# A change to a kernel

A Trainium2 kernel in raw Bass. Each change is traced through the code before it is run; then its result is given, and at the end why.

## The inputs

From the reference program:

~~~python
D_MODEL = 1024
BATCH = 1
SEQ = 2048
DEPTH = 1
CTX_LEN = 256
GRID_W = 64
SSD_HEADS = 8
SSD_HEAD_DIM = 64
SSD_WIDTH = SSD_HEADS * SSD_HEAD_DIM
SSD_GROUPS = 2
SSD_STATE = 64
SSD_CONV = 5
SSD_CHUNK = 128
SSD_XBC = SSD_WIDTH + 2 * SSD_GROUPS * SSD_STATE
DT_MIN = 0.001
DT_MAX = 0.1
GLA_HEADS = 4
GLA_KEY_DIM = 64
GLA_VAL_DIM = 128
GLA_QK = GLA_HEADS * GLA_KEY_DIM
GLA_WIDTH = GLA_HEADS * GLA_VAL_DIM
GLA_GATE_RANK = 16
GLA_GATE_NORM = 16.0
GLA_CHUNK = 64
MIX_WIDTH = SSD_WIDTH + GLA_WIDTH
IN_DIM = SSD_WIDTH + SSD_XBC + SSD_HEADS + 2 * GLA_QK + 2 * GLA_WIDTH + GLA_GATE_RANK
N_EXPERTS = 32
N_EXPERT_GROUPS = 8
EXPERTS_PER_GROUP = N_EXPERTS // N_EXPERT_GROUPS
TOP_K = 2
EXPERT_FF = 512
MOE_BLOCK = 128
NORM_EPS = 1e-6
kernel_name = 'hybrid_ssd_gla_moe_prefix_dit'
~~~

The reference program's inputs, by name, type and shape:

~~~text
x: float32 [1, 2048, 1024]
c: float32 [1, 1024]
ctx: float32 [1, 256, 1024]
c_ctx: float32 [1024]
w_mod: float32 [1, 1024, 6144]
b_mod: float32 [1, 6144]
norm1_g: float32 [1, 1024]
norm2_g: float32 [1, 1024]
w_in: float32 [1, 1024, 2840]
conv_w: float32 [1, 5, 768]
conv_b: float32 [1, 768]
dt_bias_f: float32 [1, 8]
dt_bias_b: float32 [1, 8]
a_log_f: float32 [1, 8]
a_log_b: float32 [1, 8]
d_skip: float32 [1, 8]
ssd_norm_g: float32 [1, 512]
gk_up_f: float32 [1, 16, 256]
gk_bias_f: float32 [1, 256]
gk_up_b: float32 [1, 16, 256]
gk_bias_b: float32 [1, 256]
gla_norm_g: float32 [1, 128]
w_out: float32 [1, 1024, 1024]
w_router: float32 [1024, 32]
router_bias: float32 [32]
w_gate: float32 [1, 32, 1024, 512]
w_up: float32 [1, 32, 1024, 512]
w_down: float32 [1, 32, 512, 1024]
final_norm_g: float32 [1024]
~~~

## The kernel

This version passes the check below. Parts that the changes do not touch are left out, as marked.

~~~python
from contextlib import ExitStack
import concourse.bass as bass
from concourse import mybir
ALU = mybir.AluOpType
ACT = mybir.ActivationFunctionType
F32 = mybir.dt.float32
I32 = mybir.dt.int32
AX = mybir.AxisListType.X
P = 128
D = 1024
KT = D // P
SEQ = 2048
CTX = 256
GRP = 256
LAT_GROUPS = SEQ // GRP
TILES = (SEQ + CTX) // P
CT = CTX // P
LT = SEQ // P
SH, SP_, SN = 8, 64, 64
SW = SH * SP_
# ... lines 21 to 34 left out
NE, NG, EG = 32, 8, 4
# ... lines 36 to 40 left out
R_N1, R_N2 = 2 * KT, 3 * KT
R_BM = 4 * KT
# ... lines 43 to 53 left out
T_LEN = T_GO + GW
F_TILES = 6
def hold(eng, sem, value, held):
    eng.wait_ge(sem, value)
    eng.sem_inc(held, 1)
class Names:
# ... lines 60 to 62 left out
    def __call__(self, name):
        self.made.append(self.nc.alloc_semaphore(f"{self.prefix}_{name}"))
# ... lines 65 to 68 left out
def build(nc, A, out, debug=()):
# ... lines 70 to 72 left out
    tok_rec = scratch("tok_rec", (TILES, P, T_LEN))
    feat_rec = scratch("feat_rec", (TILES, P, F_TILES * P))
# ... lines 75 to 79 left out
    with ExitStack() as top:
        def keep(name, shape, dt=F32):
            return top.enter_context(nc.sbuf_tensor(name, shape, dt))
        C = {n: keep(n, [P, P]) for n in ("ident", "ones", "gt", "lt", "gt_bd", "lt_bd")}
# ... lines 84 to 87 left out
        mod = keep("mod", [P, 6 * KT, 2])
        C["mod"] = mod
        C["cols"] = keep("cols", [P, N_ROWS])
# ... lines 91 to 93 left out
        }
        constants(nc, C)
# ... lines 96 to 103 stand in the diff
        scan_states(nc, A, C, tok_rec, 0, fwd_state)
        if "stop2" in debug:
            return
        mixer(nc, A, C, route, tok_rec, feat_rec, back_state, fwd_state, x_mid, h_rows)
        if "stop3" in debug:
            return
        with ExitStack() as ctx:
            weights = [ctx.enter_context(nc.sbuf_tensor(n, [P, 2, KT * FF], F32)) for n in ("w_gates", "w_ups", "w_downs")]
            names = Names(nc, ctx, "wts")
            loaded = [names(f"{n}_loaded") for n in ("gates", "ups", "downs")]
# ... lines 114 to 116 left out
def constants(nc, C):
    with ExitStack() as ctx:
        sem = Names(nc, ctx, "cst")
        block = ctx.enter_context(nc.Block())
# ... lines 121 to 123 left out
        def _(pool):
            n = 0
            for name in ("ident", "le_bd", "ge_bd", "gt_bd", "lt_bd"):
                pool.memset(C[name][:, :], 1.0 if name != "ident" else 0.0).then_inc(made, 1)
# ... lines 128 to 145 left out
                pool.memset(C[name + "_bd"][0:H, H:P], 0.0).then_inc(cut, 1)
                pool.memset(C[name + "_bd"][H:P, 0:H], 0.0).then_inc(cut, 1)
# ... lines 148 to 172 stand in the diff
        def _(sp):
            for at, n, src in ((R_C, KT, A["c"].rearrange("b (k p) -> (b k) p", p=P)),
                               (R_CC, KT, A["c_ctx"].rearrange("(k p) -> k p", p=P)),
                               (R_N1, KT, A["norm1_g"].rearrange("l (k p) -> (l k) p", p=P)),
                               (R_N2, KT, A["norm2_g"].rearrange("l (k p) -> (l k) p", p=P)),
                               (R_BM, 6 * KT, A["b_mod"].rearrange("l (k p) -> (l k) p", p=P)),
                               (R_CW, TAPS * 6, A["conv_w"].rearrange("l t (k p) -> (l t k) p", p=P)),
                               (R_CB, 6, A["conv_b"].rearrange("l (k p) -> (l k) p", p=P)),
# ... lines 181 to 196 stand in the diff
        def _(pe):
# ... lines 198 to 238 stand in the diff
    tok_g = tok_rec.rearrange("(g s) p f -> g p s f", s=2)
    feat_g = feat_rec.rearrange("(g s) p (n c) -> g s p n c", s=2, c=P)
    NF = 10
    col = [O_XBC + i * P for i in range(6)] + [O_Q, O_Q + P, O_K, O_K + P]
    with ExitStack() as ctx:
        sem = Names(nc, ctx, "prj")
        def sb(name, shape, dt=F32):
            return ctx.enter_context(nc.sbuf_tensor(name, shape, dt))
        def ps(name, shape):
# ... lines 248 to 254 stand in the diff
        tm = [sb(f"tm{b}", [P, 2, T_LEN]) for b in range(2)]
        soft = [sb(f"soft{b}", [P, 528]) for b in range(2)]
# ... lines 257 to 260 left out
        cols = C["cols"]
        ss = sb("ss", [P, 2, 2])
        rstd = sb("rstd", [P, 2])
        mhalf = sb("mhalf", [P, 2])
        pt = [ps(f"pt{b}", [P, 512]) for b in range(2)]
# ... lines 266 to 272 stand in the diff
        feat_ps, u_done, qk_done, conv_done, silu_done = (
            sem(n) for n in ("feat_product", "u_done", "qk_done", "conv_done", "silu_done"))
        tok_ps, tok_done = sem("tok_product"), sem("tok_done")
        small_ps, small_done, gk_ps, gk_done, g_ps, abs_done, exp_done, ln_done, min_done, g_done = (
            sem(n) for n in ("small_product", "small_copied", "gk_transposed", "gk_copied", "g_product",
                             "abs_done", "exp_done", "ln_done", "min_done", "g_done"))
        back_ps, back_done = sem("back_transposed"), sem("back_copied")
# ... lines 280 to 297 stand in the diff
            sp.dma_start(dtb[:, SH:2 * SH], A["dt_bias_b"]).then_inc(small_loaded, 16)
            sp.dma_start(up[0:RANK, 0:GQK], A["gk_up_f"][0]).then_inc(small_loaded, 16)
# ... lines 300 to 306 stand in the diff
                    sp.dma_start(feat_g[it][s], fm[:, 4:10, s * P:(s + 1) * P]).then_inc(feat_stored, 16)
                sp.wait_ge(tok_done, 2 if is_ctx else 2 + it * 6)
                sp.wait_ge(g_done, it * 2 + 2)
                sp.wait_ge(back_done, it * 4 + 4)
                if is_ctx:
# ... lines 312 to 317 stand in the diff
            sp.wait_ge(stored[1], 16 * (LAT_GROUPS // 2 + 1))
        @block.scalar
# ... lines 320 to 332 stand in the diff
            def body(it, use, buf, is_ctx, after):
                for n in range(5):
                    act.wait_ge(feat_ps, it * 5 + (n + 1))
                    if n < 3:
                        if n == 0 and not is_ctx:
                            act.wait_ge(conv_done, it)
                        act.activation(u_raw[:, 2 * n:2 * n + 2, :], pf[(n) % 2][:, :, :], ACT.Copy).then_inc(u_done, 1)
                    else:
                        if n == 3 and not is_ctx:
# ... lines 342 to 346 left out
                act.activation(fm[:, 0:6, :], fm[:, 0:6, :], ACT.Silu).then_inc(silu_done, 1)
# ... lines 348 to 352 left out
                for s in range(2):
                    for part in ("v",) if is_ctx else ("z", "g", "v"):
                        act.wait_ge(tok_ps, base + (n + 1))
                        if n == 0 and not is_ctx:
                            act.wait_ge(stored[buf], use * 16 + 16 * buf)
                        o = {"z": T_Z, "g": T_GO, "v": T_V}[part]
                        act.activation(tm[buf][:, s, o:o + 512], pz[n % 2][:, :],
                                       ACT.Copy if part == "v" else ACT.Silu).then_inc(tok_done, 1)
                        n += 1
                for s in range(2):
# ... lines 363 to 368 stand in the diff
                    act.wait_ge(abs_done, it * 4 + 2 * s + 2)
                    act.activation(soft[s][:, :], soft[s][:, :], ACT.Exp, scale=-1.0).then_inc(exp_done, 1)
                for s in range(2):
                    act.wait_ge(exp_done, it * 2 + (s + 1))
                    act.activation(soft[s][:, :], soft[s][:, :], ACT.Ln, bias=1.0).then_inc(ln_done, 1)
            act.sem_inc(stored[1], 16)
            steps(act, head, body)
        @block.gpsimd
        def _(pool):
            pool.memset(mhalf[:, :], -0.5).then_inc(const_done, 1)
            pool.memset(gkT[:, :, :], 1.0).then_inc(const_done, 1)
            pool.wait_ge(const_done, 2)
            def head(it, use, buf, is_ctx):
                if not is_ctx:
                    hold(pool, x_free, it, pool_held)
                pool.dma_start(xg[:, :, :], ctx_d if is_ctx else x_d[it - 1]).then_inc(x_loaded, 16)
                pool.wait_ge(ss_done, it + 1)
                if not is_ctx:
                    pool.wait_ge(xn_done, it)
                pool.tensor_tensor(rstd[:, :], ss[:, :, 0], ss[:, :, 1], ALU.add).then_inc(rstd_done, 1)
                hold(pool, rstd_done, it * 3 + 1, pool_held)
                pool.tensor_scalar(rstd[:, :], rstd[:, :], 1.0 / D, EPS, ALU.mult, ALU.add).then_inc(rstd_done, 1)
                pool.wait_ge(rstd_done, it * 3 + 2)
                pool.tensor_tensor(rstd[:, :], rstd[:, :], mhalf[:, :], ALU.pow).then_inc(rstd_done, 1)
            def body(it, use, buf, is_ctx, after):
                if after is not None:
                    head(*after)
            steps(pool, head, body)
        @block.tensor
        def _(pe):
            pe.wait_ge(wsm_done, 2)
            pe.wait_ge(const_done, 2)
            pe.wait_ge(small_loaded, 16 * 6)
            def turned(it, use, buf, is_ctx, rounds):
# ... lines 403 to 415 left out
            def body(it, use, buf, is_ctx, after):
                pe.wait_ge(ht_done, it * 4 + 4)
                h = hT[buf]
                for n in range(5):
                    if n >= 2 or not is_ctx:
# ... lines 421 to 425 left out
                    for f in range(2):
                        for k in range(KT):
                            c0 = col[2 * n + f]
# ... lines 429 to 434 stand in the diff
                for s in range(2):
                    for k in range(KT):
                        pe.matmul(psm[:, s * 32:s * 32 + 32], h[:, k, s * P:(s + 1) * P], w_small[:, k, :],
                                  start=(k == 0), stop=False)
                    mm = pe.matmul(psm[:, s * 32:s * 32 + 16], C["ones"][0:1, :], dtb[0:1, :], start=False, stop=True)
                mm.then_inc(small_ps, 1)
                n = 0
                base = 0 if is_ctx else 2 + (it - 1) * 6
                for s in range(2):
                    for part in ("v",) if is_ctx else ("z", "g", "v"):
                        if n >= 2:
                            pe.wait_ge(tok_done, base + (n - 1))
                        elif n == 0 and not is_ctx:
                            pe.wait_ge(min_done, it * 4)
                            pe.wait_ge(abs_done, it * 4)
                        o = {"z": O_Z, "g": O_G, "v": O_V}[part]
# ... lines 451 to 453 left out
                        mm.then_inc(tok_ps, 1)
                        n += 1
# ... lines 456 to 461 stand in the diff
                mm.then_inc(gk_ps, 1)
                pe.wait_ge(gk_done, it + 1)
# ... lines 464 to 466 left out
                pe.wait_ge(silu_done, it + 1)
                pe.wait_ge(qk_done, it * 2 + 2)
                for s in range(2):
                    for half in range(2):
# ... lines 471 to 473 left out
                        elif after is not None:
                            pe.wait_ge(ht_done, it * 4 + 8)
                        else:
                            pe.wait_ge(ht_done, it * 4 + 4)
                        tiles = (0, 1, 2, 3) if half == 0 else (4, 8, 9)
# ... lines 479 to 484 stand in the diff
            dve.wait_ge(w_loaded, 16 * KT)
            for j in range(2):
                dve.tensor_copy(w_small[:, :, 8 * j:8 * j + 8], w[:, :, O_DT:O_DT + 8])
            dve.tensor_copy(w_small[:, :, 16:32], w[:, :, O_GK:O_GK + 16]).then_inc(wsm_done, 2)
            dve.wait_ge(small_loaded, 16 * 6)
            def head(it, use, buf, is_ctx):
                dve.wait_ge(rstd_done, it * 3 + 3)
                for s in range(2):
                    i = dve.tensor_scalar(xg[:, s, :], xg[:, s, :], rstd[:, s:s + 1], None, ALU.mult)
                i.then_inc(xn_done, 1)
                who = 1 if is_ctx else 0
                for q in range(4):
# ... lines 497 to 502 left out
                    if q == 3:
                        dve.sem_inc(x_free, 1)
            def body(it, use, buf, is_ctx, after):
# ... lines 506 to 525 left out
                if not is_ctx:
                    dve.wait_ge(abs_done, it * 4)
                    dve.wait_ge(min_done, it * 4)
# ... lines 529 to 534 stand in the diff
                if not is_ctx:
                    dve.wait_ge(stored[buf], use * 16 + (0 if buf == 0 else 16))
                for s in range(2):
# ... lines 538 to 549 left out
                for s in range(2):
                    dve.wait_ge(ln_done, it * 2 + (s + 1))
                    dve.wait_ge(min_done, it * 4 + 4)
                    dve.scalar_tensor_tensor(out=t[:, s, T_GF:T_GF + 512], in0=soft[s][:, 0:512], scalar=-1 / 16.0,
# ... lines 554 to 560 stand in the diff
    _, past, _, past_bd = direction(C, d)
    g0 = T_GF + d * GQK
    pe.matmul(small[:, 0:GQK], past_bd[:, :], rec[:, g0:g0 + GQK], start=True, stop=True)
    pe.matmul(small[:, 256:264], past[:, :], dta, start=True, stop=True)
    for g in range(2):
        pe.matmul(small[64 * g:64 * g + 64, 264:268], C["ones"][:, 0:64], dta[:, 4 * g:4 * g + 4], start=True, stop=True)
    for pair in range(2):
        mm = pe.matmul(small[:, 268 + 2 * pair:270 + 2 * pair], rec[:, g0 + P * pair:g0 + P * (pair + 1)],
# ... lines 569 to 572 left out
        self.it = c if r is None else r * 4 + c
# ... lines 574 to 578 left out
def scan_states(nc, A, C, tok_rec, d, state_out):
    first, second = (1, 0) if d else (0, 1)
    LAST = TILES if d else CT
    with ExitStack() as ctx:
        sem = Names(nc, ctx, f"sc{d}")
        def sb(name, shape, dt=F32):
            return ctx.enter_context(nc.sbuf_tensor(f"{name}_s{d}", shape, dt))
        def ps(name, shape):
            return ctx.enter_context(nc.psum_tensor(f"{name}_s{d}", shape, F32))
# ... lines 588 to 593 left out
        small, p_ssd = ([ps(f"{n}{b}", [P, 512]) for b in range(2)] for n in ("small", "p_ssd"))
        p_gla = [[ps(f"p_gla{c}{b}", [P, 2, P]) for c in range(2)] for b in range(2)]
        sp_held = sem("sp_held")
        loaded = [sem(f"rec{b}_loaded") for b in range(4)]
# ... lines 598 to 602 left out
        block = ctx.enter_context(nc.Block())
        a_d = A["a_log_b" if d else "a_log_f"]
        def rounds(eng, *parts):
            def static(i):
                for n, f in parts:
                    if 0 <= i + n < LAST:
                        f(Turn(i + n))
# ... lines 610 to 619 left out
        def _(sp):
            sp.dma_start(nega[:, :], a_d.to_broadcast([P, SH])).then_inc(a_loaded, 16)
            for b in range(4):
                sp.sem_inc(saved[b], 16)
            def load(t):
# ... lines 625 to 627 left out
                sp.dma_start(rec[t.b4][:, :], tok_rec[at][:, 0:T_Z]).then_inc(loaded[t.b4], 16)
# ... lines 629 to 642 left out
        def _(act):
            act.wait_ge(a_loaded, 16)
            act.activation(nega[:, :], nega[:, :], ACT.Exp).then_inc(a_exp, 1)
            def exponentials(t):
                act.wait_ge(small_ps, t.it + 1)
                if t.least >= 4:
                    act.wait_ge(next_done, t.it - 3)
                act.activation(ex[t.b4][:, :], small[t.b2][:, 0:272], ACT.Exp).then_inc(ex_done, 1)
            rounds(act, (2, exponentials))
        @block.tensor
        def _(pe):
            def sums(t):
                pe.wait_ge(dta_done, t.it + 1)
                if t.least >= 2:
                    pe.wait_ge(ex_done, t.it - 1)
                state_products(pe, C, d, rec[t.b4], dta[t.b2][:, :], small[t.b2]).then_inc(small_ps, 1)
            def products(t):
                pe.wait_ge(scaled, t.it + 1)
                pe.wait_ge(kend_done, t.it + 1)
                if t.least >= 2:
                    pe.wait_ge(next_done, t.it - 1)
                state_matmuls(pe, rec[t.b4], xw[t.b2], kend[t.b2], p_ssd[t.b2], p_gla[t.b2]).then_inc(states_ps, 1)
            rounds(pe, (0, products), (2, sums))
        @block.vector
        def _(dve):
# ... lines 668 to 675 left out
            def log_decays(t):
                dve.wait_ge(loaded[t.b4], t.use4 * 16 + 16)
# ... lines 678 to 680 left out
            def weighted(t):
# ... lines 682 to 687 left out
                dve.tensor_tensor(xw[t.b2][:, :].rearrange("p (h c) -> p h c", h=SH),
                                  rec[t.b4][:, 0:SW].rearrange("p (h c) -> p h c", h=SH),
                                  wend[t.b2][:, :].unsqueeze(2).to_broadcast([P, SH, SP_]), ALU.mult).then_inc(scaled, 1)
# ... lines 691 to 709 left out
def update_states(dve, it, ex, p_ssd, p_gla, now, nxt, first, second, decayed, mid_done, next_done):
# ... lines 711 to 718 left out
    dve.tensor_tensor(n, h, ex[:, 264:268].unsqueeze(2).to_broadcast([P, 4, SP_]), ALU.mult).then_inc(decayed, 1)
# ... lines 720 to 729 left out
        self.it, self.use, self.buf, self.later, self.reused = it, use, buf, later, reused
def pipeline(eng, ahead, front, output, tail):
    def at(n):
        return Step(n, n // 2, n % 2, n >= 1, n >= 2) if 0 <= n < LT else None
    def turn(done, before, now, after):
# ... lines 735 to 750 left out
def mixer(nc, A, C, route, tok_rec, feat_rec, back_state, fwd_state, x_mid, h_rows):
    mod, ident = C["mod"], C["ident"]
# ... lines 753 to 759 left out
    with ExitStack() as ctx:
        sem = Names(nc, ctx, "mix")
        def sb(name, shape, dt=F32):
            return ctx.enter_context(nc.sbuf_tensor(f"{name}_m", shape, dt))
        def ps(name, shape):
            return ctx.enter_context(nc.psum_tensor(f"{name}_m", shape, F32))
# ... lines 766 to 782 left out
        yi, y, junk = sb("yi", [P, 2, SW]), sb("y", [P, SW]), sb("junk", [P, D])
# ... lines 784 to 789 left out
        small, py = ps("small", [P, 512]), ps("py", [P, 512])
# ... lines 791 to 793 left out
        rec_loaded, x_loaded = [sem(f"rec{b}_loaded") for b in range(2)], [sem(f"x{b}_loaded") for b in range(2)]
# ... lines 795 to 805 left out
        pool_held = sem("pool_held")
# ... lines 807 to 810 left out
        block = ctx.enter_context(nc.Block())
# ... lines 812 to 821 left out
        def _(sp):
# ... lines 823 to 825 left out
            sp.dma_start(nega[:, 0:SH], A["a_log_f"].to_broadcast([P, SH])).then_inc(setup, 16)
            sp.dma_start(nega[:, SH:], A["a_log_b"].to_broadcast([P, SH])).then_inc(setup, 16)
            sp.dma_start(skip[:, :], A["d_skip"].to_broadcast([P, SH])).then_inc(setup, 16)
            sp.dma_start(st[0][:, :, :].rearrange("p a b -> p (a b)"), fwd_state[0]).then_inc(setup, 16)
            def ahead(s):
                if s.reused:
                    sp.wait_ge(mix_done, s.it - 1)
                sp.dma_start(rec[s.buf][:, :], tok_rec[s.it + CT]).then_inc(rec_loaded[s.buf], 16)
                sp.dma_start(feat[s.buf][:, :, :].rearrange("p a b -> p (a b)"), feat_rec[s.it + CT]).then_inc(rec_loaded[s.buf], 16)
# ... lines 835 to 842 left out
        def _(pool):
            pool.sem_inc(x_buf_free, 1)
# ... lines 845 to 872 left out
            def stream_norm(s):
# ... lines 874 to 877 left out
                pool.tensor_scalar(rsx[:, :], ssx[:, :], 1.0 / D, EPS, ALU.mult, ALU.add).then_inc(rx_step, 1)
                pool.wait_ge(rx_step, it + 1)
                pool.tensor_tensor(rsx[:, :], rsx[:, :], mhalf[:, 0:1], ALU.pow).then_inc(rx_done, 1)
                if s.later:
# ... lines 882 to 884 left out
                    pool.sem_inc(x_buf_free, 1)
# ... lines 886 to 924 left out
        def _(act):
            act.wait_ge(setup, 16 * (KT + 5))
            act.activation(nega[:, :], nega[:, :], ACT.Exp).then_inc(a_exp, 1)
            def ahead(s):
# ... lines 929 to 932 left out
                act.activation(ex[:, :], small[:, 0:288], ACT.Exp).then_inc(ex_done, 1)
# ... lines 934 to 1006 left out
        def _(pe):
# ... lines 1008 to 1045 left out
            def turned(s):
# ... lines 1047 to 1168 left out
        def _(dve):
# ... lines 1170 to 1227 left out
                dve.tensor_scalar(mT[:, 4:8, :], tr[1][:, :].rearrange("p (a b) -> p a b", a=4), C["cols"][:, R_GG:R_GG + 1],
                                  None, ALU.mult).then_inc(t_v, 1)
# ... lines 1230 to 1322 left out
            def first(s):
# ... lines 1324 to 1336 left out
def slots(nc, A, C, route, slot_tok, weights, w_loaded, x_mid, h_rows):
    logits, plan = route["logits"], route["plan"]
    with ExitStack() as ctx:
        sem = Names(nc, ctx, "slt")
        def sb(name, shape, dt=F32):
            return ctx.enter_context(nc.sbuf_tensor(f"{name}_r", shape, dt))
        def ps(name, shape):
            return ctx.enter_context(nc.psum_tensor(f"{name}_r", shape, F32))
        s, sel, selm, eq = (sb(n, [P, LT, NE]) for n in ("sig", "sel", "selm", "eq"))
        hot = [sb(f"hot{j}", [P, LT, NE]) for j in range(2)]
        both, base = sb("both", [P, LT, NE]), sb("base", [P, LT, NE])
        bias = sb("bias", [P, NE])
# ... lines 1349 to 1370 left out
        bias_loaded, made, sig_done, both_done, ranks_ps, lec_done, bend_ps, slot_done, cleared, scattered, chain = (
# ... lines 1372 to 1374 left out
        block = ctx.enter_context(nc.Block())
        @block.sync
        def _(sp):
            sp.dma_start(bias[:, :], A["router_bias"].rearrange("(a e) -> a e", a=1).to_broadcast([P, NE])).then_inc(bias_loaded, 16)
            for n in range(3):
                load_part(sp, A, weights, w_loaded, n, 0, slice(0, 1))
            for n in range(3):
                sp.wait_ge(w_loaded[n], 16)
                load_part(sp, A, weights, w_loaded, n, 1, slice(1, 2))
        @block.scalar
        def _(act):
            act.activation(s[:, :, :], logits[:, :, :], ACT.Sigmoid).then_inc(sig_done, 1)
        @block.tensor
        def _(pe):
            pe.wait_ge(both_done, 1)
            pe.matmul(excl[:, :, :], C["lt"][:, :], both[:, :, :], start=True, stop=True)
            pe.matmul(tot[:, :, :], C["ones"][:, :], both[:, :, :], start=True, stop=True).then_inc(ranks_ps, 1)
            pe.wait_ge(lec_done, 1)
            pe.matmul(pb[:, 0:NE], C["ones"][0:NE, :], lec[:, :], start=True, stop=True).then_inc(bend_ps, 1)
        @block.gpsimd
        def _(pool):
# ... lines 1396 to 1419 left out
        def _(dve):
# ... lines 1421 to 1477 left out
            then(dve.tensor_tensor(diag[:, :], nblk[0:NE, :], C["ident"][0:NE, 0:NE], ALU.mult))
# ... lines 1479 to 1513 left out
def experts(nc, A, C, route, slot_tok, parts, w_loaded, h_rows, x_mid):
    mod, ident, plan = C["mod"], C["ident"], route["plan"]
# ... lines 1516 to 1519 left out
    with ExitStack() as ctx:
        sem = Names(nc, ctx, "exp")
        def sb(name, shape, dt=F32):
            return ctx.enter_context(nc.sbuf_tensor(f"{name}_e", shape, dt))
        def ps(name, shape):
            return ctx.enter_context(nc.psum_tensor(f"{name}_e", shape, F32))
# ... lines 1526 to 1528 left out
        xg = [sb(f"xg{b}", [P, D]) for b in range(2)]
# ... lines 1530 to 1542 left out
            sem(n) for n in ("pool_held", "sync_held", "act_held", "toks_loaded", "idx_ready", "gate_spread",
                             "gate_done", "w_hi_done", "w_lo_done", "piece_used", "x_transposed", "x_hi_done", "x_lo_done",
                             "silu_done", "h_done", "h_transposed", "h_hi_done", "h_lo_done",
                             "y_copied", "y_free", "y_done", "y_stored"))
        block = ctx.enter_context(nc.Block())
# ... lines 1548 to 1557 left out
        def _(sp):
            sp.wait_ge(gate_done, 2)
            def body(r, u):
                b = r * 2 + u
                with sp.If(entry(sp, b, PL_LOAD, 1) > 0):
                    order, par, e = entry(sp, b, PL_ORDER, NE - 1), entry(sp, b, PL_PAR, 1), entry(sp, b, PL_NEXT, NE - 1)
                    for n, split in enumerate((-6, -2, 2)):
                        hold(sp, w_loaded[n], order * 16 + 16, sync_held)
                        hold(sp, lo_done, b * 6 + (CREDIT + split), sync_held)
                        load_part(sp, A, parts, w_loaded, n, e, bass.ds(1 - par, 1))
            pairs(sp, body)
        @block.gpsimd
        def _(pool):
# ... lines 1571 to 1586 left out
            def body(r, u):
                b = r * 2 + u
                hold(pool, xt_ps, b * 2 + 6, pool_held)
                hold(pool, gathered[u], r * 16 + 32, pool_held)
                fetch(b + 4, u)
                pool.tensor_copy(to[1 - u][:, :], toks[:, bass.ds(b + 1, 1), 0:2].rearrange("p a b -> p (a b)")).then_inc(to_ready, 1)
                pool.wait_ge(y_copied, b * 2 + 4)
                pool.tensor_tensor(yb[:, :], yb[:, :], gate_bc[:, :], ALU.mult).then_inc(y_done, 1)
                hold(pool, y_done, b + 1, pool_held)
                pool.indirect_dma_start(out=x_mid, out_offset=bass.IndirectOffsetOnAxis(ap=to[u][:, 0:1], axis=0),
                                        in_=yb[:, :], in_offset=None, compute_op=ALU.add).then_inc(stored, 16)
                pool.wait_ge(stored, b * 16 + 16)
                pool.sem_inc(y_free, 1)
# ... lines 1600 to 1602 left out
        SPLITS = {5: (0, 1, 1), 6: (2, 0, 0), 7: (2, 1, 0), 8: (1, 0, 1), 9: (1, 1, 1), 10: (0, 0, 2)}
# ... lines 1604 to 1606 left out
        def _(act):
# ... lines 1608 to 1630 left out
            def body(r, u):
# ... lines 1632 to 1634 left out
                def piece(s):
                    part, half, n = SPLITS[s]
# ... lines 1637 to 1739 left out
            def body(r, u):
                b = r * 2 + u
                pars = [entry(dve, b + n, PL_PAR, 1) for n in range(3)]
                def piece(s):
                    part, half, n = SPLITS[s]
                    dve.wait_ge(hi_done, b * 6 + (s + 1))
                    low(s, part, half, bass.ds(pars[n], 1))
                piece(5)
                dve.wait_ge(used, b * 6 + 4)
                dve.wait_ge(silu_done, b + 1)
                dve.tensor_tensor(h[:, :], pu[:, :], hs[:, :], ALU.mult).then_inc(h_done, 1)
                piece(6)
                dve.wait_ge(hhi_done, b + 1)
                dve.tensor_tensor(h_lo[:, :, :], ph[:, :].rearrange("p (k c) -> p k c", k=KF), h_hi[:, :, :].bitcast(F32),
                                  ALU.subtract).then_inc(hlo_done, 1)
                piece(7)
                piece(8)
                features(b + 2, u)
                piece(9)
                piece(10)
            pairs(dve, body)
def combine(nc, A, x_mid, out):
# ... lines 1762 to 1764 left out
    with ExitStack() as ctx:
        sem = Names(nc, ctx, "cmb")
        def sb(name, shape, dt=F32):
            return ctx.enter_context(nc.sbuf_tensor(f"{name}_c", shape, dt))
        xr = [sb(f"x{b}", [P, D]) for b in range(LT)]
        o = [sb(f"o{b}", [P, D]) for b in range(NB)]
        junk, fg = sb("junk", [P, D]), sb("fg", [P, D])
# ... lines 1772 to 1777 left out
        block = ctx.enter_context(nc.Block())
        @block.sync
        def _(sp):
            for t in range(LT):
                sp.dma_start(xr[t][:, :], x_mid_t[t]).then_inc(x_loaded[t], 16)
                if t == 1:
                    sp.dma_start(fg[:, :], A["final_norm_g"].rearrange("(a d) -> a d", a=1).to_broadcast([P, D])).then_inc(fg_loaded, 16)
            for t in range(LT):
                sp.wait_ge(o_done, t + 1)
                sp.dma_start(out_t[t], o[t % NB][:, :]).then_inc(stored[t % NB], 16)
            for b in range(NB):
                sp.wait_ge(stored[b], 16 * (LT // NB))
        @block.gpsimd
        def _(pool):
            pool.memset(mhalf[:, :], -0.5).then_inc(half_done, 1)
            pool.wait_ge(half_done, 1)
            for t in range(LT):
                pool.wait_ge(ss_done, t + 1)
                pool.tensor_scalar(ss[t][:, :], ss[t][:, :], 1.0 / D, EPS, ALU.mult, ALU.add).then_inc(r_step, 1)
                pool.wait_ge(r_step, t + 1)
                pool.tensor_tensor(ss[t][:, :], ss[t][:, :], mhalf[:, :], ALU.pow).then_inc(r_done, 1)
        @block.scalar
        def _(act):
            for t in range(LT):
                act.wait_ge(x_loaded[t], 16)
                if t:
                    act.wait_ge(ss_done, t)
                act.activation(junk[:, :], xr[t][:, :], ACT.Square, accum_out=ss[t][:, :]).then_inc(ss_done, 1)
        @block.vector
        def _(dve):
            dve.wait_ge(fg_loaded, 16)
            for t in range(LT):
                dve.wait_ge(r_done, t + 1)
                if t >= NB:
                    dve.wait_ge(stored[t % NB], 16 * (t // NB))
                dve.scalar_tensor_tensor(out=o[t % NB][:, :], in0=xr[t][:, :], scalar=ss[t][:, :], in1=fg[:, :],
                                         op0=ALU.mult, op1=ALU.mult).then_inc(o_done, 1)
# ... lines 1815 to 1834 left out
~~~

## The check

Each version is built for the chip and then run in the instruction-level simulator with its race detector on. The run must end, and the outputs must be finite and agree with the reference within bounds. A version can fail by a data race, a semaphore race, a deadlock, NaN or inf, wrong values, a read of memory that it has not written, or a refusal by the build. The simulator fills memory that was never written with NaN and refuses most reads of bytes that still belong to an earlier tile.

## Change 1, to the kernel above

~~~diff
--- before.py
+++ after.py
@@ -96,8 +96,10 @@
         with ExitStack() as ctx:
             w = ctx.enter_context(nc.sbuf_tensor("w_in_sb", [P, KT, IN_DIM], F32))
             w_loaded = Names(nc, ctx, "inp")("w_in_loaded")
-            modulation(nc, A, C, w, w_loaded)
-            projection(nc, A, C, w, w_loaded, tok_rec, feat_rec)
+            cond = ctx.enter_context(nc.sbuf_tensor("cond_silu", [P, KT, 32], F32))
+            sel = ctx.enter_context(nc.sbuf_tensor("sum_quarters", [P, 2], F32))
+            modulation(nc, A, C, cond, sel, w, w_loaded)
+            projection(nc, A, C, w, w_loaded, cond, sel, tok_rec, feat_rec)
         if "stop1" in debug:
             return
         scan_states(nc, A, C, tok_rec, 1, back_state)
@@ -148,25 +150,33 @@
             pool.memset(C["halves"][0:H, 1:2], 0.0).then_inc(cut, 1)
             pool.memset(C["halves"][H:P, 0:1], 0.0).then_inc(cut, 1)
             pool.wait_ge(cut, m + 10)
-def modulation(nc, A, C, w_in_sb, w_in_loaded):
+MW = 512
+EARLY = 2 * D // MW
+SLABS = 6 * D // MW
+def slab_products(pe, acc, cond, slab, ks):
+    for k in ks:
+        j = k % 4
+        mm = pe.matmul(acc[32 * j:32 * j + 32, :], cond[:, k, :], slab[:, k - ks[0], :], start=(k < 4), stop=(k >= 4))
+    return mm
+def turn_line(pe, turn, line, sel):
+    for m in range(MW // P):
+        mm = pe.matmul(turn[:, m, :], line[:, m * P:(m + 1) * P], sel[:, :], start=True, stop=True)
+    return mm
+def modulation(nc, A, C, cond, sel, w_in_sb, w_in_loaded):
     mod = C["mod"]
-    W = 512
-    STEPS = 6 * D // W
-    w_d = A["w_mod"].rearrange("l (k p) (n c) -> l n p k c", p=P, c=W)[0]
+    w_d = A["w_mod"].rearrange("l (k p) (n c) -> l n p k c", p=P, c=MW)[0]
     with ExitStack() as ctx:
         sem = Names(nc, ctx, "mod")
-        slab = [ctx.enter_context(nc.sbuf_tensor(f"w_mod{b}", [P, KT, W], F32)) for b in range(3)]
+        slab = [ctx.enter_context(nc.sbuf_tensor(f"w_mod{b}", [P, KT, MW], F32)) for b in range(EARLY)]
         rows = ctx.enter_context(nc.sbuf_tensor("rows", [N_ROWS, P], F32))
-        cond = ctx.enter_context(nc.sbuf_tensor("cond_silu", [P, KT, 2], F32))
-        line = [ctx.enter_context(nc.sbuf_tensor(f"line{b}", [2, W], F32)) for b in range(3)]
+        line = [ctx.enter_context(nc.sbuf_tensor(f"line{b}", [P, MW], F32)) for b in range(2)]
         rows_t = ctx.enter_context(nc.psum_tensor("rows_t", [P, N_ROWS], F32))
         cols = C["cols"]
-        bias = cols[:, R_BM:R_BM + 6 * KT]
-        acc = [ctx.enter_context(nc.psum_tensor(f"mod_acc{b}", [2, W], F32)) for b in range(3)]
-        turn = ctx.enter_context(nc.psum_tensor("mod_turn", [P, 6 * KT, 2], F32))
-        loaded = [sem(f"slab{b}_loaded") for b in range(3)]
-        small, turned, copied, silu_done, slab_used, line_done, lines_turned, added, scaled = (
-            sem(n) for n in ("small_loaded", "rows_transposed", "cols_copied", "silu_done", "slab_used", "line_done",
+        acc = [ctx.enter_context(nc.psum_tensor(f"mod_acc{b}", [P, MW], F32)) for b in range(2)]
+        turn = ctx.enter_context(nc.psum_tensor("mod_turn", [P, 2 * KT, 2], F32))
+        loaded = [sem(f"slab{b}_loaded") for b in range(EARLY)]
+        small, cleared, turned, copied, silu_done, slab_used, line_done, lines_turned, added, scaled = (
+            sem(n) for n in ("small_loaded", "cond_cleared", "rows_transposed", "cols_copied", "silu_done", "slab_used", "line_done",
                              "lines_turned", "added", "scaled"))
         block = ctx.enter_context(nc.Block())
         @block.sync
@@ -181,16 +191,17 @@
                                (R_SG, 4, A["ssd_norm_g"].rearrange("l (k p) -> (l k) p", p=P)),
                                (R_GG, 1, A["gla_norm_g"])):
                 sp.dma_start(rows[at:at + n, :], src).then_inc(small, 16)
-            sp.sem_inc(slab_used, 3)
-            with sp.Fori(0, STEPS // 3) as r:
-                for u in range(3):
-                    sp.wait_ge(slab_used, r * 3 + (u + 1))
-                    sp.dma_start(slab[u][:, :, :], w_d[r * 3 + u]).then_inc(loaded[u], 16)
+            for n in range(EARLY):
+                sp.dma_start(slab[n][:, :, :], w_d[n]).then_inc(loaded[n], 16)
             for k in range(KT):
                 sp.dma_start(w_in_sb[:, k, :], A["w_in"][0][k * P:(k + 1) * P, :]).then_inc(w_in_loaded, 16)
+        @block.gpsimd
+        def _(pool):
+            pool.memset(cond[:, :, :], 0.0).then_inc(cleared, 1)
         @block.scalar
         def _(act):
             act.wait_ge(copied, 1)
+            act.wait_ge(cleared, 1)
             for j in range(2):
                 act.activation(cond[:, :, j], cols[:, KT * j:KT * (j + 1)], ACT.Silu).then_inc(silu_done, 1)
         @block.tensor
@@ -198,41 +209,36 @@
             pe.wait_ge(small, 16 * 9)
             pe.transpose(rows_t[:, :], rows[:, :], C["ident"][0:N_ROWS, 0:N_ROWS]).then_inc(turned, 1)
             pe.wait_ge(silu_done, 2)
-            with pe.Fori(0, STEPS // 3) as r:
-                for u in range(3):
-                    pe.wait_ge(loaded[u], r * 16 + 16)
-                    pe.wait_ge(line_done, r * 3 + (u + 1))
-                    for k in range(KT):
-                        mm = pe.matmul(acc[u][:, :], cond[:, k, :], slab[u][:, k, :], start=(k == 0), stop=(k == KT - 1))
-                    mm.then_inc(slab_used, 1)
-                for u in range(3):
-                    pe.wait_ge(line_done, r * 3 + (u + 4))
-                    for m in range(W // P):
-                        mm = pe.matmul(turn[:, bass.ds(r * 12 + (4 * u + m), 1), :], line[u][:, m * P:(m + 1) * P], C["ident"][0:2, 0:2],
-                                       start=True, stop=True)
-                    mm.then_inc(lines_turned, 1)
+            for n in range(EARLY):
+                pe.wait_ge(loaded[n], 16)
+                if n >= 2:
+                    pe.wait_ge(line_done, n - 1)
+                slab_products(pe, acc[n % 2], cond, slab[n], range(KT)).then_inc(slab_used, 1)
+                if n:
+                    pe.wait_ge(line_done, n)
+                    turn_line(pe, turn[:, 4 * (n - 1):4 * n, :], line[(n - 1) % 2], sel).then_inc(lines_turned, 1)
+            pe.wait_ge(line_done, EARLY)
+            turn_line(pe, turn[:, 4 * (EARLY - 1):4 * EARLY, :], line[(EARLY - 1) % 2], sel).then_inc(lines_turned, 1)
         @block.vector
         def _(dve):
+            dve.tensor_reduce(sel[:, :], C["ident"][:, :].rearrange("p (j c) -> p c j", j=4)[:, 0:2, :], AX, ALU.add)
             dve.wait_ge(turned, 1)
             dve.tensor_copy(cols[:, :], rows_t[:, :]).then_inc(copied, 1)
             dve.wait_ge(copied, 1)
-            dve.sem_inc(line_done, 3)
-            dve.sem_inc(lines_turned, 3)
-            with dve.Fori(0, STEPS // 3) as r:
-                for u in range(3):
-                    dve.wait_ge(slab_used, r * 3 + (u + 4))
-                    dve.wait_ge(lines_turned, r * 3 + (u + 1))
-                    dve.tensor_copy(line[u][:, :], acc[u][:, :]).then_inc(line_done, 1)
-            dve.wait_ge(lines_turned, 3 + STEPS)
-            dve.tensor_tensor(mod[:, :, :], turn[:, :, :], bias.unsqueeze(2).to_broadcast([P, 6 * KT, 2]),
+            for n in range(EARLY):
+                dve.wait_ge(slab_used, n + 1)
+                if n >= 2:
+                    dve.wait_ge(lines_turned, n - 1)
+                dve.tensor_copy(line[n % 2][:, :], acc[n % 2][:, :]).then_inc(line_done, 1)
+            dve.wait_ge(lines_turned, EARLY)
+            dve.tensor_tensor(mod[:, 0:2 * KT, :], turn[:, :, :], cols[:, R_BM:R_BM + 2 * KT].unsqueeze(2).to_broadcast([P, 2 * KT, 2]),
                               ALU.add).then_inc(added, 1)
             dve.wait_ge(added, 1)
-            for n, part in enumerate((1, 4)):
-                s = mod[:, part * KT:(part + 1) * KT, :]
-                dve.scalar_tensor_tensor(out=s, in0=s, scalar=1.0, in1=cols[:, R_N1 + KT * n:R_N1 + KT * (n + 1)].unsqueeze(2).to_broadcast([P, KT, 2]),
-                                         op0=ALU.add, op1=ALU.mult).then_inc(scaled, 1)
-            dve.wait_ge(scaled, 2)
-def projection(nc, A, C, w, w_loaded, tok_rec, feat_rec):
+            s = mod[:, KT:2 * KT, :]
+            dve.scalar_tensor_tensor(out=s, in0=s, scalar=1.0, in1=cols[:, R_N1:R_N1 + KT].unsqueeze(2).to_broadcast([P, KT, 2]),
+                                     op0=ALU.add, op1=ALU.mult).then_inc(scaled, 1)
+            dve.wait_ge(scaled, 1)
+def projection(nc, A, C, w, w_loaded, cond, sel, tok_rec, feat_rec):
     mod, ident = C["mod"], C["ident"]
     x_d = A["x"].rearrange("b (g s p) d -> (b g) p s d", s=2, p=P)
     ctx_d = A["ctx"].rearrange("b (s p) d -> b p s d", p=P)[0]
@@ -248,7 +254,9 @@
             return ctx.enter_context(nc.psum_tensor(name, shape, F32))
         w_small = sb("w_small", [P, KT, 32])
         xg = sb("xg", [P, 2, D])
-        junk = ps("sq_junk", [P, 512])
+        macc = ps("mod_acc", [P, MW])
+        slab = sb("w_mod_half", [P, KT // 2, MW])
+        line = sb("mod_line", [P, MW])
         hT = [sb(f"hT{b}", [P, KT, GRP]) for b in range(2)]
         u_raw = sb("u_raw", [P, 6, GRP])
         fm = sb("fm", [P, NF, GRP])
@@ -266,7 +274,7 @@
         pf = [ps(f"pf{b}", [P, 2, GRP]) for b in range(2)]
         pz = [ps(f"pz{b}", [P, 512]) for b in range(2)]
         psm = ps("psm", [P, 512])
-        pool_held = sem("pool_held")
+        pool_held, sp_held = sem("pool_held"), sem("sp_held")
         small_loaded, x_loaded = sem("small_loaded"), sem("x_loaded")
         x_free, ss_done, rstd_done, xn_done = (sem(n) for n in ("x_free", "ss_done", "rstd_done", "xn_done"))
         ht_ps, ht_done = sem("ht_transposed"), sem("ht_done")
@@ -280,18 +288,17 @@
         stored, feat_stored = [sem("tm0_stored"), sem("tm1_stored")], sem("fm_stored")
         const_done, wsm_done, junk_done = sem("const_done"), sem("w_small_done"), sem("junk_done")
         conv_step, hT_free = sem("conv_step"), sem("hT_free")
+        slab_loaded, half_used, line_done, line_turned, mod_added, mod_scaled = (
+            sem(n) for n in ("slab_loaded", "half_slab_used", "line_done", "line_turned", "mod_added", "mod_scaled"))
+        w_mod_d = A["w_mod"].rearrange("l (h k p) (n c) -> l n h p k c", p=P, c=MW, h=2)[0]
+        LATE = SLABS - EARLY
         block = ctx.enter_context(nc.Block())
         def steps(eng, head, body):
             def static(it):
                 return it, it // 2, it % 2, it == 0
             head(*static(0))
-            body(*static(0), static(1))
-            with eng.Fori(0, LAT_GROUPS // 2 - 1) as r:
-                first, second = (r * 2 + 1, r, 1, False), (r * 2 + 2, r + 1, 0, False)
-                body(*first, second)
-                body(*second, (r * 2 + 3, r + 1, 1, False))
-            body(*static(LAT_GROUPS - 1), static(LAT_GROUPS))
-            body(*static(LAT_GROUPS), None)
+            for it in range(LAT_GROUPS + 1):
+                body(*static(it), static(it + 1) if it < LAT_GROUPS else None)
         @block.sync
         def _(sp):
             sp.dma_start(dtb[:, 0:SH], A["dt_bias_f"]).then_inc(small_loaded, 16)
@@ -300,7 +307,11 @@
             sp.dma_start(up[0:RANK, GQK:2 * GQK], A["gk_up_b"][0]).then_inc(small_loaded, 16)
             sp.dma_start(up[RANK:RANK + 1, 0:GQK], A["gk_bias_f"]).then_inc(small_loaded, 16)
             sp.dma_start(up[RANK:RANK + 1, GQK:2 * GQK], A["gk_bias_b"]).then_inc(small_loaded, 16)
+            sp.dma_start(slab[:, :, :], w_mod_d[EARLY][0]).then_inc(slab_loaded, 16)
             def body(it, use, buf, is_ctx, after):
+                if after is not None:
+                    hold(sp, half_used, it * 2 + 1, sp_held)
+                    sp.dma_start(slab[:, :, :], w_mod_d[it + EARLY][1]).then_inc(slab_loaded, 16)
                 sp.wait_ge(silu_done, it + 1)
                 sp.wait_ge(qk_done, it * 2 + 2)
                 for s in range(2):
@@ -312,6 +323,9 @@
                     sp.dma_start(tok_g[0][:, :, 0:T_Z], tm[buf][:, :, 0:T_Z]).then_inc(stored[buf], 16)
                 else:
                     sp.dma_start(tok_g[it], tm[buf][:, :, :]).then_inc(stored[buf], 16)
+                if after is not None and not (type(it) is int and it == LATE - 1):
+                    hold(sp, half_used, it * 2 + 2, sp_held)
+                    sp.dma_start(slab[:, :, :], w_mod_d[it + EARLY + 1][0]).then_inc(slab_loaded, 16)
             steps(sp, lambda *step: None, body)
             sp.wait_ge(feat_stored, 32 * (LAT_GROUPS + 1))
             sp.wait_ge(stored[0], 16 * (LAT_GROUPS // 2 + 1))
@@ -320,13 +334,15 @@
         def _(act):
             def head(it, use, buf, is_ctx):
                 act.wait_ge(x_loaded, it * 16 + 16)
+                if type(it) is not int or it >= 2:
+                    act.wait_ge(g_done, it * 2 - 2)
                 for s in range(2):
                     for h in range(2):
                         if s + h:
                             act.wait_ge(junk_done, it * 4 + 2 * s + h)
                         elif not is_ctx:
                             act.wait_ge(junk_done, it * 4)
-                        act.activation(junk[:, :], xg[:, s, h * 512:(h + 1) * 512], ACT.Square,
+                        act.activation(soft[0][:, 0:512], xg[:, s, h * 512:(h + 1) * 512], ACT.Square,
                                        accum_out=ss[:, s, h:h + 1]).then_inc(junk_done, 1)
                 act.wait_ge(junk_done, it * 4 + 4)
                 act.sem_inc(ss_done, 1)
@@ -363,6 +379,8 @@
                     act.wait_ge(g_ps, it * 2 + (s + 1))
                     if not is_ctx:
                         act.wait_ge(g_done, it * 2)
+                    if s == 0:
+                        act.wait_ge(junk_done, it * 4 + (8 if after is not None else 4))
                     act.activation(soft[s][:, 0:512], pz[s][:, :], ACT.Abs).then_inc(abs_done, 1)
                     act.activation(soft[s][:, 512:528], small_sb[:, s, 0:16], ACT.Abs).then_inc(abs_done, 1)
                 for s in range(2):
@@ -429,6 +447,11 @@
                             mm = pe.matmul(pf[n % 2][:, f, :], w[:, k, c0:c0 + P], h[:, k, :],
                                            start=(k == 0), stop=(k == KT - 1))
                     mm.then_inc(feat_ps, 1)
+                if after is not None:
+                    pe.wait_ge(slab_loaded, it * 32 + 16)
+                    if not is_ctx:
+                        pe.wait_ge(mod_added, it)
+                    slab_products(pe, macc, cond, slab, range(KT // 2)).then_inc(half_used, 1)
                 if not is_ctx:
                     pe.wait_ge(gk_done, it)
                     pe.wait_ge(small_done, it)
@@ -456,6 +479,9 @@
                         split = (1, 2) if is_ctx else (3, 4)
                         if after is not None and n in split:
                             turned(*after, range(2) if n == split[0] else range(2, 4))
+                if after is not None:
+                    pe.wait_ge(slab_loaded, it * 32 + 32)
+                    slab_products(pe, macc, cond, slab, range(KT // 2, KT)).then_inc(half_used, 1)
                 pe.wait_ge(small_done, it + 1)
                 for s in range(2):
                     mm = pe.transpose(psm[0:RANK, 128 + s * P:256 + s * P], small_sb[:, s, 16:32], ident[:, :])
@@ -479,6 +505,9 @@
                         for j, f in enumerate(tiles):
                             mm = pe.transpose(pt[q % 2][:, j * P:(j + 1) * P], fm[:, f, s * P:(s + 1) * P], ident[:, :])
                         mm.then_inc(back_ps, 1)
+                if after is not None:
+                    pe.wait_ge(line_done, it + 1)
+                    turn_line(pe, macc[:, 0:8].rearrange("p (m c) -> p m c", c=2), line, sel).then_inc(line_turned, 1)
             steps(pe, head, body)
         @block.vector
         def _(dve):
@@ -529,6 +558,11 @@
                 dve.tensor_copy(small_sb[:, :, :], psm[:, 0:64].rearrange("p (s c) -> p s c", s=2)).then_inc(small_done, 1)
                 if after is not None:
                     head(*after)
+                if after is not None:
+                    dve.wait_ge(half_used, it * 2 + 2)
+                    if not is_ctx:
+                        dve.wait_ge(line_turned, it)
+                    dve.tensor_copy(line[:, :], macc[:, :]).then_inc(line_done, 1)
                 dve.wait_ge(gk_ps, it + 1)
                 dve.tensor_copy(gkT[0:RANK, :, :], psm[0:RANK, 128:384].rearrange("p (s c) -> p s c", s=2)).then_inc(gk_done, 1)
                 t = tm[buf]
@@ -554,7 +588,17 @@
                                              in1=t[:, s, T_GF:T_GF + 512], op0=ALU.mult, op1=ALU.add)
                     dve.tensor_tensor(t[:, s, T_DT:T_DT + 16], t[:, s, T_DT:T_DT + 16], soft[s][:, 512:528],
                                       ALU.add).then_inc(g_done, 1)
+                if after is not None:
+                    dve.wait_ge(line_turned, it + 1)
+                    dve.tensor_tensor(mod[:, bass.ds(it * 4 + 2 * KT, 4), :], macc[:, 0:8].rearrange("p (m c) -> p m c", c=2),
+                                      cols[:, bass.ds(it * 4 + (R_BM + 2 * KT), 4)].unsqueeze(2).to_broadcast([P, 4, 2]),
+                                      ALU.add).then_inc(mod_added, 1)
             steps(dve, head, body)
+            dve.wait_ge(mod_added, LATE)
+            s4 = mod[:, 4 * KT:5 * KT, :]
+            dve.scalar_tensor_tensor(out=s4, in0=s4, scalar=1.0, in1=cols[:, R_N2:R_N2 + KT].unsqueeze(2).to_broadcast([P, KT, 2]),
+                                     op0=ALU.add, op1=ALU.mult).then_inc(mod_scaled, 1)
+            dve.wait_ge(mod_scaled, 1)
 def direction(C, d):
     return (C["le"], C["gt"], C["le_bd"], C["gt_bd"]) if d == 0 else (C["ge"], C["lt"], C["ge_bd"], C["lt_bd"])
 def state_products(pe, C, d, rec, dta, small):
~~~

### Trace

1. Hunks in order.
- Top level: adds `cond` [P,KT,32] and `sel` [P,2], both outliving `modulation`.
- `modulation`: only slabs 0..3 (`EARLY` = 2*1024/512 = 4, `SLABS` = 12), four `slab` buffers, two `acc` banks of 128 partitions, `turn` [P,16,2], a GpSimd clear of `cond`.
- `projection` buffers: PSUM `junk` becomes `macc`; adds `slab` [P,4,512] and `line` [P,512].
- `steps` is unrolled, it = 0..8.
- Sync: half-slab loads on `slab_loaded`, gated by `half_used`.
- Scalar: Square junk goes to `soft[0][:, 0:512]`, with waits on `g_done` and `junk_done`.
- Tensor: two half products and a turn per group.
- Vector: line copy, `mod` add, final scale.

2. Arithmetic of `slab_products`. For k = 0..3 the output is `acc[32j:32j+32]`, j = k, start=True; for k = 4..7, j = k-4 accumulates. The four open groups share one bank, so does one start destroy another's sum? The Trainium skill's PSUM page gives the zero region as the bank times the quadrants written; each group owns one quadrant, so none does. An output at partition 96 with M = 32 is a column tile the TensorE page allows (0/32/64/96). Contraction is over all 128 rows, so there is no row-tile conflict. All 128 partitions get written.

3. `sel`: ident viewed as p c j, first two c, summed over j: `sel[p,c]` = 1 where p mod 32 = c. `turn_line` gives line.T @ sel, [128,2], the sum of the four quarters for each condition. Rows 2..31 of a quarter come from zeroed `cond` columns, hence 0. Is `sel` ordered before the PE reads it? It carries no increment, but later Vector instructions carry `line_done`, and the PE waits for that. The PSUM page calls the Vector queue strict FIFO. The output of the reduce is finished before the first `line_done`.

4. `cond`: `pool.memset(cond...)` increments `cleared`; ACT waits for it, then writes columns 0 and 1; PE waits `silu_done` 2. In `projection` `cond` and `sel` are only read. That block comes after the modulation block.

5. Early loop by hand.
- PE n=0: acc0, slab_used 1. n=1: acc1; waits line_done 1; turns line0 into turn[0:4].
- n=2: line_done 1 permits acc0; then line_done 2, turn line1.
- n=3: line_done 2 permits acc1; line_done 3, turn line0. Tail: line_done 4, turn line1.
- DVE n=2 waits lines_turned 1 before line0; n=3 waits 2; the end waits 4.

No wait is ahead of its producer. The add covers chunks 0..15 with `R_BM`..+16; scale is part 1 with `R_N1`, as before. Each slab has its own load semaphore.

6. Late slabs, data. "l (h k p) (n c)" with h=2 gives k=4 per half. Group it uses slab it+4: it=0 is slab 4, `mod` chunks 16..19; it=7 is slab 11, chunks 44..47. First half uses `range(KT // 2)`, slab index k; second uses k-4, start=False. Does anything touch `macc` between the halves? The printed code between writes `psm`, `pz`, `pt`; the turn comes at the body's end. The sum survives.

7. `macc` ordering. DVE copies at half_used 2it+2; PE turns into `macc[:, 0:8]` at line_done it+1; DVE adds at line_turned it+1; the next first half waits `mod_added` it. For it=1 that is 1. Every handover in the bank is closed, so no bank conflict. `line` is rewritten only after line_turned it, and all of `line` is written.

8. `slab` ordering. Preload raises slab_loaded to 16; PE waits 0*32+16, raises half_used to 1; SP holds 1, loads half 1 (32); PE waits 32, half_used 2; SP holds 2, loads slab 5 half 0 (48); PE at it=1 waits 48. Middle, it=4: 144 and 160, half_used 9 and 10. Last, it=7: 240 and 256, and the next load is skipped by `it == LATE - 1`, LATE = 8. One load is in flight at a time, so the shared semaphore is unambiguous.

9. `soft[0]` as junk. head(0) and head(1) run before any use. head(2), in body 1, waits g_done 2, which is both increments of group 0, after DVE's last read of `soft`. head(8) waits 14, groups 0..6. Abs at s=0 waits junk_done 4it+8: heads 0..it+1 give 4(it+2), exact; body 8 wants 36, and nine heads give 36. Does ACT call head(after) before that Abs? The call is among left-out lines 348 to 352; the printed code after them holds no call. The call must therefore sit earlier, since later hunks show none.

10. Deadlock. ACT in body it now needs DVE's g part of body it-1. That DVE part needs ln_done of it-1 (ACT already past), gk_ps of it-1, and half_used 2(it-1)+2, from PE body it-1. PE body it-1 needs ACT body it-1 and the SP load at the start of SP body it-1. That SP point needs results of it-2 only, plus half_used 2(it-1)+1.
PE body it's first half needs mod_added it, from DVE's end of body it-1, which needs line_turned from PE's end of body it-1. DVE head(it+1) needs transposes made in the token loop, before PE's second half; the line copy stands after head. PE's last transposes want ht_done 4it+8, given in DVE head, before the line copy. All edges run backward in group number or downward in a body, so no cycle appears.

11. Late `mod` writes against head reads: DVE writes chunks from 16 up; scale and shift of the first norm are chunks 0..15, ready from the modulation block. The head's exact reads are left out. The end waits mod_added 8 before scaling chunks 32..39 with `R_N2`, then waits mod_scaled.

12. Space. PSUM: pt 2, pf 2, pz 2, psm 1, macc 1 = 8 banks, as with `junk`. SBUF in projection grows by 8192 + 2048 + 1024 + 8 bytes. Among the printed buffers are w 90880, w_small 1024, xg 8192, hT 16384, u_raw 6144, fm 10240 and soft 4224; the terms of T_LEN and several tensors are left out, so no total can be formed. An estimate with `tm` near 47 KiB lies a few KiB below 208 KiB: a residual risk. Modulation holds 88.75 + 64 + about 6 KiB, lighter.

13. Weighing. Operands are legal: PSUM is touched only by PE and DVE, and Square now writes SBUF. The riskiest new access is the Square into `soft[0]`, closed by `act.wait_ge(g_done, it * 2 - 2)` and by the `junk_done` wait before Abs. Next is the single bank `macc`, closed by `pe.wait_ge(mod_added, it)`. No fault was found; SBUF space and the left-out head call are what remain. The forecast is a pass.

Verdict before the run: it passes the check (chance of passing: 77 in 100).

### Result

The version passed the check. It also gave the right result on a Trainium2 chip.

## Why change 1 passed

A near version failed with a data race:

~~~text
PsumBankConflict: PSUM bank conflict (core 0): PE WRITE(psm) and the earlier DVE READ(psm) both use PSUM bank 7, partitions 0-31, and nothing orders them: the earlier instruction is DVE instruction #77 and engine PE is only synchronized with DVE instructions through #76.
Prior Instruction I-2200 : DVE TensorTensor wait:S[prj_line_turned]>=1 out=[dt.float32@mod_set+32:[[96, 128], [1, 8]]] in=[dt.float32@psm_set+384:[[512, 128], [1, 8]], dt.float32@cols_set+48:[[121, 128], [1, 4], [0, 2]]] op=AluOpType.add  update:S[prj_mod_added]++1
[cut]
~~~

From that version to this one:

~~~diff
--- before.py
+++ after.py
@@ -298,11 +298,6 @@
                 return it, it // 2, it % 2, it == 0
             head(*static(0))
-            body(*static(0), static(1))
-            with eng.Fori(0, LAT_GROUPS // 2 - 1) as r:
-                first, second = (r * 2 + 1, r, 1, False), (r * 2 + 2, r + 1, 0, False)
-                body(*first, second)
-                body(*second, (r * 2 + 3, r + 1, 1, False))
-            body(*static(LAT_GROUPS - 1), static(LAT_GROUPS))
-            body(*static(LAT_GROUPS), None)
+            for it in range(LAT_GROUPS + 1):
+                body(*static(it), static(it + 1) if it < LAT_GROUPS else None)
         @block.sync
         def _(sp):
@@ -456,5 +451,5 @@
                     pe.wait_ge(slab_loaded, it * 32 + 16)
                     if not is_ctx:
-                        pe.wait_ge(line_done, it)
+                        pe.wait_ge(mod_added, it)
                     slab_products(pe, macc, cond, slab, range(KT // 2)).then_inc(half_used, 1)
                 if not is_ctx:
@@ -513,7 +508,5 @@
                 if after is not None:
                     pe.wait_ge(line_done, it + 1)
-                    if not is_ctx:
-                        pe.wait_ge(mod_added, it)
-                    turn_line(pe, psm[:, 384:392].rearrange("p (m c) -> p m c", c=2), line, sel).then_inc(line_turned, 1)
+                    turn_line(pe, macc[:, 0:8].rearrange("p (m c) -> p m c", c=2), line, sel).then_inc(line_turned, 1)
             steps(pe, head, body)
         @block.vector
@@ -598,5 +591,5 @@
                 if after is not None:
                     dve.wait_ge(line_turned, it + 1)
-                    dve.tensor_tensor(mod[:, bass.ds(it * 4 + 2 * KT, 4), :], psm[:, 384:392].rearrange("p (m c) -> p m c", c=2),
+                    dve.tensor_tensor(mod[:, bass.ds(it * 4 + 2 * KT, 4), :], macc[:, 0:8].rearrange("p (m c) -> p m c", c=2),
                                       cols[:, bass.ds(it * 4 + (R_BM + 2 * KT), 4)].unsqueeze(2).to_broadcast([P, 4, 2]),
                                       ALU.add).then_inc(mod_added, 1)
~~~

The easiest place to break is the bank that takes the turned line. DVE reads it late in a body, when PE may already be at work for the next group. In the passing version the line is turned into `macc[:, 0:8]`. PE's next write to `macc` is the first half product, and `pe.wait_ge(mod_added, it)` stands just before it; at it=1 that means after the first add. The other handovers in `macc` are closed by `half_used`, `line_done` and `line_turned`.

The near version turned into `psm[:, 384:392]`. There `mod_added` was waited for only before the next turn, at the end of the body. The `psm` products of it=1 come earlier, behind `gk_done` and `small_done`, which DVE raises before the add. The message names the reader: DVE #77, the add that waits `prj_line_turned` >= 1. PE is ordered only through #76. The part printed does not name the PE instruction. Likely it is the small product of it=1, because the later transposes into `psm` wait `small_done` 2, raised after #77.

The columns are disjoint, but the message forbids unordered use of one bank, and the PSUM page states the same by bank and quadrant, as a hardware error. No chip run of the near version is shown. The change in `steps` plays no part in this fault: the add of it=0 and the `psm` products of it=1 stand in the same order with the loop or without it.

The trace in hindsight. One clause of step 13 is false as written: PSUM is not touched only by PE and DVE, since ACT reads `pf` and `pz` in `projection`; it holds for `macc`, and nothing in the verdict rests on more. Step 7 decides: it walks `macc` from copy to turn to add and closes the next write with `mod_added`, 1 at it=1, which is the order the near version lacked for `psm`. The counts of steps 8 and 9 recount correctly: 144 and 160 with `half_used` 9 and 10 at it=4, 240 and 256 at it=7, 36 for nine heads. Step 9 placed ACT's `head` call in left-out lines, step 10 used left-out waits, and step 12 guessed "`tm` near 47 KiB". The result settles that the build found the space and that the simulator found no race or deadlock there.

To carry over. When a new PSUM result is put in spare columns of a bank another product uses, check that PE's next write anywhere in that bank and quadrant waits for the new reader, not only PE's next write to those columns.
